# A change to a kernel

A Trainium2 kernel in raw Bass. Each change is traced through the code before it is run; then its result is given, and at the end why.

## The inputs

From the reference program:

~~~python
D_MODEL = 1024
BATCH = 1
SEQ = 512
DEPTH = 1
CHUNK = 64
POOL_WIDTH = D_MODEL // 2
POOL_GROUPS = 4
POOL_GROUP_DIM = POOL_WIDTH // POOL_GROUPS
POOL_WINDOWS = (2, 4, 8, 16)
CONV_WIDTH = D_MODEL // 2
CONV_K = 31
D_FF = 4 * D_MODEL
IN_COLS = POOL_WIDTH + 2 * CONV_WIDTH + 2 * D_MODEL
EPS = 1e-6
DEPTH_2 = 2
N_A_LAYERS = DEPTH_2 // 2
N_B_LAYERS = DEPTH_2 - N_A_LAYERS
A_HEADS = 8
A_DK = 128
A_DV = 128
A_CONV = 4
A_CHUNK = 64
A_QK = A_HEADS * A_DK
A_V = A_HEADS * A_DV
A_IN = 2 * A_QK + 2 * A_V + 2 * A_HEADS
B_HEADS = 16
B_KV_HEADS = 4
B_GROUP = B_HEADS // B_KV_HEADS
B_DH = 64
B_WINDOW = 128
B_BLOCK = 128
FFN_DIM = 2816
FFN_CONV = 3
_drawn_inputs = setup_inputs
def setup_inputs(seed=0):
    out = dict(first_inputs(seed))
    for name, value in second_inputs(seed + 1).items():
        if name != "x":
            out[name + "_2"] = value
    return out
def setup_inputs(seed=0):
    import zlib
    import numpy as np
    out = dict(_drawn_inputs(seed))
    spreads = {}
    factors = {'conv_ln_b': 5.376,
     'a_onorm_2': 3.128,
     'kv_norm_2': 4.917,
     'kv_b_2': 5.575,
     'b_norm_2': 8.0,
     'b_b_q_2': 8.0,
     'b_b_o_2': 14.699,
     'f_conv_b_2': 4.492,
     'b_sinks_2': 8.0}
    for name, (base, spread) in spreads.items():
        noise = np.random.default_rng([zlib.crc32(name.encode()), seed]).standard_normal(out[name].shape)
        drawn = base * np.exp(spread * noise) if base else spread * noise
        out[name] = __import__('jax').numpy.asarray(drawn.astype(out[name].dtype))
    for name, factor in factors.items():
        out[name] = (out[name] * factor).astype(out[name].dtype)
    return out
~~~

## The kernel

This version passes the check below. Parts that the changes do not touch are left out, as marked.

~~~python
from contextlib import ExitStack
import numpy as np
import concourse.bass as bass
from concourse import mybir
from concourse.alu_op_type import AluOpType as ALU
ACT = mybir.ActivationFunctionType
F32 = mybir.dt.float32
F32R = mybir.dt.float32r
P = 128
T = 512
NCH = T // P
HT = T // 2
D = 1024
KT = D // P
EPS = 1e-6
CONV_K = 31
# ... lines 17 to 19 left out
SLOTS = 4
# ... lines 21 to 38 left out
U_END = U_FFN1 + sum(2 * g + 8 for g in MID_GROUPS)
_cols = {}
_n = 0
for _name, _width in (
    ("mix_pre", KT), ("mix_post", KT), ("mlp_pre", KT), ("mlp_post", KT), ("a_norm", KT), ("kv_norm", KT),
# ... lines 44 to 47 left out
):
    _cols[_name] = (_n, _width)
    _n += _width
NPAR = _n
# ... lines 52 to 61 left out
def build(nc, io):
    with ExitStack() as ctx:
# ... lines 64 to 68 left out
        so_far = {"one": 0, "sq": 0, "ss": 0, "hi": 0, "row": 0, "half": 0, "added": 0}
        for tag, squared, split in (("n0", 8, 8), ("ln", 4, 4), ("post0", 8, 0), ("n1", 8, 8), ("post1", 8, 0),
                                    ("na", 8, 8), ("nf0", 8, 8), ("kv", 8, 8), ("bn", 0, 8), ("n_f1", 8, 8),
                                    ("fin", 8, 0)):
            NORMS[tag] = dict(so_far)
            NORMS[tag]["R"] = so_far.get("R", 0)
            so_far["one"] += (squared > 0) + (tag in POST)
            so_far["row"] += (squared > 0 and tag != "n1") + (tag in POST)
            so_far["sq"] += squared + (tag in POST)
            so_far["half"] += tag in POST
            so_far["added"] += tag in POST and tag != "post0"
            so_far["ss"] += max(squared - (2 if tag in POST else 1), 0)
            so_far["hi"] += split
            so_far["R"] = NORMS[tag]["R"] + (tag in ("n0", "na", "nf0", "kv", "n_f1")) \
                + 2 * (tag in ("post0", "post1"))
        KINDS = {"hi": "hi", "lo": "hi", "sq": "sq", "ss": "ss", "sum": "one", "ms": "one", "rt": "one", "row": "row",
                 "R": "R", "half": "half", "added": "added"}
        FFN_STEPS = dict(half=2, pad=2, c0=44, tap=88, th=22, gate=22, prod=22, hi=22, lo=22)
        def shared(name):
            tag, _, kind = name.rpartition("_")
            if tag in NORMS and kind in KINDS:
                return "norm_" + kind, NORMS[tag][KINDS[kind]]
            if tag in ("f0", "f1") and kind in FFN_STEPS:
                return "ffn_" + kind, FFN_STEPS[kind] if tag == "f1" else 0
            return name, 0
        def S(name):
            name = shared(name)[0]
            if name not in sems:
                sems[name] = ctx.enter_context(nc.semaphore(name))
            return sems[name]
        X = sb("X", KT * T)
        pairA = (sb("A_hi", KT * T, F32R), sb("A_lo", KT * T, F32R))
        pairB = (sb("B_hi", KT * T, F32R), sb("B_lo", KT * T, F32R))
        Y = sb("Y", KT * T)
        raw = sb("w_raw", SLOTS * 1024)
        w_hi = sb("w_hi", SLOTS * 1024, F32R)
        w_lo = sb("w_lo", SLOTS * 1024, F32R)
        par = sb("par", NPAR)
# ... lines 107 to 119 left out
        ps = [ctx.enter_context(nc.psum_tensor(f"ps{b}", [P, 512], F32)) for b in range(8)]
        def par_col(name, k=0):
            c = _cols[name][0] + k
            return par[:, c:c + 1] if isinstance(c, int) else par[:, bass.ds(c, 1)]
        def tile(buf, m, n=1):
            return buf[:, m * T:(m + n) * T] if isinstance(m, int) else buf[:, bass.ds(m * T, n * T)]
# ... lines 126 to 158 left out
        def count(name, n):
            return n + CREDIT.get(name, 0) + shared(name)[1]
        def credit(eng, *names):
            for name in names:
                eng.sem_inc(S(name), CREDIT[name])
# ... lines 164 to 166 left out
        def split_hi(act, r, s):
            act.wait_ge(S(f"raw_in{s}"), 16 * (r + 1))
            act.wait_ge(S(f"unit_done{s}"), count(f"unit_done{s}", r))
            c = slice(s * 1024, (s + 1) * 1024)
            nc.scalar.activation(w_hi[:, c], raw[:, c], ACT.Copy).then_inc(S(f"w_hi{s}"), 1)
        def split_lo(dve, r, s):
            dve.wait_ge(S(f"w_hi{s}"), count(f"w_hi{s}", r + 1))
            c = slice(s * 1024, (s + 1) * 1024)
            nc.vector.tensor_tensor(w_lo[:, c], raw[:, c], w_hi[:, c].bitcast(F32), ALU.subtract)\
                .then_inc(S(f"w_lo{s}"), 1)
        def split_lo_half(dve, r, s, part):
            if part == 0:
                dve.wait_ge(S(f"w_hi{s}"), count(f"w_hi{s}", r + 1))
            c = slice(s * 1024 + part * 512, s * 1024 + (part + 1) * 512)
            last = nc.vector.tensor_tensor(w_lo[:, c], raw[:, c], w_hi[:, c].bitcast(F32), ALU.subtract)
            if part:
                last.then_inc(S(f"w_lo{s}"), 1)
        def split_lo_pool(pool, r, s):
            pool.wait_ge(S(f"w_hi{s}"), count(f"w_hi{s}", r + 1))
            c = slice(s * 1024, (s + 1) * 1024)
            nc.gpsimd.tensor_tensor(w_lo[:, c], raw[:, c], w_hi[:, c].bitcast(F32), ALU.subtract)\
                .then_inc(S(f"w_lo{s}"), 1)
        def ahead(eng, split, r, k):
            split(eng, r + (k + LEAD) // SLOTS, (k + LEAD) % SLOTS)
        def unit_wait(pe, r, s):
            pe.wait_ge(S(f"w_hi{s}"), count(f"w_hi{s}", r + 1))
            pe.wait_ge(S(f"w_lo{s}"), count(f"w_lo{s}", r + 1))
            pe.wait_ge(S(f"evac{(s + 2) % SLOTS}"), count(f"evac{(s + 2) % SLOTS}", r + 1 if s >= 2 else r))
        def blocks(pe, bank, s, pair, first, n, at=0, wait=None):
            for k in range(n):
                if wait:
                    wait(k)
# ... lines 199 to 204 left out
        def part_blocks(pe, bank, s, pair, first, end, total=KT, wait=None):
            for k in range(first, end):
                if wait:
                    wait(k)
                c = slice(s * 1024 + k * P, s * 1024 + (k + 1) * P)
                hi, lo = tile(pair[0], k), tile(pair[1], k)
                pe.matmul(ps[bank][:], w_hi[:, c], hi, start=k == 0, stop=False)
                pe.matmul(ps[bank][:], w_hi[:, c], lo, start=False, stop=False)
                last = pe.matmul(ps[bank][:], w_lo[:, c], hi, start=False, stop=k == total - 1)
            return last
        def two_units(pe, r, pair, wait, late, n=KT):
            for s in range(2):
                unit_wait(pe, r, s)
                part_blocks(pe, s, s, pair, 0, n - late, n, wait)
            for s in range(2):
                part_blocks(pe, s, s, pair, n - late, n, n, wait).then_inc(S(f"unit_done{s}"), 1)
        def open_bank(s, spare):
            return s if s < 2 else spare + s - 2
        def open_segment(pe, r, s, pair, first, end, wait, spare):
            if first == 0:
                pe.wait_ge(S(f"w_hi{s}"), count(f"w_hi{s}", r + 1))
                pe.wait_ge(S(f"w_lo{s}"), count(f"w_lo{s}", r + 1))
                if s < 2:
                    pe.wait_ge(S(f"evac{s + 2}"), count(f"evac{s + 2}", r))
            last = part_blocks(pe, open_bank(s, spare), s, pair, first, end, KT, wait)
            if end == KT:
                last.then_inc(S(f"unit_done{s}"), 1)
        def open_hi(pe, r, s, pair, k, spare):
            if k == 0:
                pe.wait_ge(S(f"w_hi{s}"), count(f"w_hi{s}", r + 1))
                pe.wait_ge(S(f"w_lo{s}"), count(f"w_lo{s}", r + 1))
                if s < 2:
                    pe.wait_ge(S(f"evac{s + 2}"), count(f"evac{s + 2}", r))
            c = slice(s * 1024 + k * P, s * 1024 + (k + 1) * P)
            out = ps[open_bank(s, spare)][:]
            pe.matmul(out, w_hi[:, c], tile(pair[0], k), start=k == 0, stop=False)
            pe.matmul(out, w_lo[:, c], tile(pair[0], k), start=False, stop=False)
        def open_lo(pe, s, pair, k, spare):
            c = slice(s * 1024 + k * P, s * 1024 + (k + 1) * P)
            last = pe.matmul(ps[open_bank(s, spare)][:], w_hi[:, c], tile(pair[1], k), start=False, stop=k == KT - 1)
            if k == KT - 1:
                last.then_inc(S(f"unit_done{s}"), 1)
        def open_row(pe, tag):
# ... lines 248 to 271 stand in the diff
                pe.wait_ge(S(tag + "_hi"), count(tag + "_hi", k + 1))
                for s in range(3):
                    open_hi(pe, r, s, pair, k, spare)
                pe.wait_ge(S(tag + "_lo"), count(tag + "_lo", k + 1))
                for s in range(3):
                    open_lo(pe, s, pair, k, spare)
            token_sums(pe, tag, KT, 2)
            open_segment(pe, r, 3, pair, 0, KT, wait, spare)
        def open_late(pe, r, pair, tag, spare, late=2):
            wait = pair_wait(tag)(pe)
            for s in range(3):
                open_segment(pe, r, s, pair, 0, KT - late, wait, spare)
            token_sums(pe, tag, KT, 2)
            for s in range(3):
                open_segment(pe, r, s, pair, KT - late, KT, wait, spare)
            open_row(pe, tag)
            open_segment(pe, r, 3, pair, 0, KT, wait, spare)
        def unit_after_opening(pe, r, s, pair):
            pe.wait_ge(S(f"w_hi{s}"), count(f"w_hi{s}", r + 1))
            pe.wait_ge(S(f"w_lo{s}"), count(f"w_lo{s}", r + 1))
            pe.wait_ge(S(f"evac{s}"), count(f"evac{s}", r))
            blocks(pe, s % 2, s, pair, 0, KT).then_inc(S(f"unit_done{s}"), 1)
        def unit(pe, r, s, pair, n=KT, wait=None):
            unit_wait(pe, r, s)
            blocks(pe, s % 2, s, pair, 0, n, wait=wait).then_inc(S(f"unit_done{s}"), 1)
# ... lines 297 to 343 stand in the diff
                nc.scalar.activation(part_of(R, side), part_of(ps[POST_BANKS[post][2][side]], side), ACT.Copy)                    .then_inc(S(post + "_R"), 1)
            for m in range(KT):
                if m == 0:
                    act.wait_ge(S(xtag), count(xtag, 1))
                    nc.scalar.activation(part_of(tile(pair[0], 0), 0), part_of(tile(X, 0), 0), ACT.Copy,
                                         scale=par_col(g, 0))
                    row_copy(0)
                    act.wait_ge(S(xtag), count(xtag, 3))
                    nc.scalar.activation(part_of(tile(pair[0], 0), 1), part_of(tile(X, 0), 1), ACT.Copy,
                                         scale=par_col(g, 0)).then_inc(S(tag + "_hi"), 1)
                    row_copy(1)
                else:
                    act.wait_ge(S(xtag), count(xtag, m + 3))
                    nc.scalar.activation(tile(pair[0], m), tile(X, m), ACT.Copy, scale=par_col(g, m))\
                        .then_inc(S(tag + "_hi"), 1)
                square(act, tag, m, tile(X, m))
        def square(act, tag, m, src, scale=1.0):
            if m > 1:
                act.wait_ge(S(tag + "_ss"), count(tag + "_ss", max(1, m - 2)))
            nc.scalar.activation(tile(SQ, m % 2), src, ACT.Square, scale=scale).then_inc(S(tag + "_sq"), 1)
        def part_of(ap, side):
            return ap[:, side * HT:(side + 1) * HT]
        def square_part(act, tag, side, src, scale=1.0):
            if side == 0:
                act.wait_ge(S(tag + "_ss"), count(tag + "_ss", KT - 3))
            nc.scalar.activation(part_of(tile(SQ, (KT - 1) % 2), side), src, ACT.Square, scale=scale)\
                .then_inc(S(tag + "_sq"), 1)
        def norm_lo(dve, tag, g, pair, m):
            dve.wait_ge(S(tag + "_hi"), count(tag + "_hi", m + 1))
            nc.vector.scalar_tensor_tensor(out=tile(pair[1], m), in0=tile(X, m), scalar=par_col(g, m),
                                           in1=tile(pair[0], m).bitcast(F32), op0=ALU.mult, op1=ALU.subtract)\
                .then_inc(S(tag + "_lo"), 1)
# ... lines 376 to 393 left out
        def token_sums(pe, tag, n, bank):
            pe.wait_ge(S(tag + "_ss"), count(tag + "_ss", n - 1))
            for c in range(NCH):
                last = pe.matmul(ps[bank][:, c:c + 1], SS[:, c * P:(c + 1) * P], ones[:, 0:1],
                                 start=c == 0, stop=c == NCH - 1)
            last.then_inc(S(tag + "_sum"), 1)
# ... lines 400 to 421 left out
        def side_blocks(pe, bank, pair, side, first, end, n):
            s = SLOTS - 1
            for k in range(first, end):
                c = slice(s * 1024 + k * P, s * 1024 + (k + 1) * P)
                hi, lo = part_of(tile(pair[0], k), side), part_of(tile(pair[1], k), side)
                out = part_of(ps[bank[side]], side)
                pe.matmul(out, w_hi[:, c], hi, start=k == 0, stop=False)
                pe.matmul(out, w_hi[:, c], lo, start=False, stop=False)
                last = pe.matmul(out, w_lo[:, c], hi, start=False, stop=k == n - 1)
# ... lines 431 to 433 left out
        def last_unit(pe, pair, tag, n=KT):
# ... lines 435 to 441 left out
            side_blocks(pe, out, pair, 1, n // 2, n, n).then_inc(S(f"unit_done{SLOTS - 1}"), 1)
# ... lines 443 to 453 left out
            spread(pe, tok[:, NCH:2 * NCH], rows[1], range(2, NCH)).then_inc(S(tag + "_row"), 1)
        def norm_row(act, tag, bank=2):
            act.wait_ge(S(tag + "_row"), count(tag + "_row", 1))
            nc.scalar.activation(R[:], ps[bank + 1][:], ACT.Copy).then_inc(S(tag + "_R"), 1)
        def pair_wait(tag):
            def wait(pe):
                def at(k):
                    pe.wait_ge(S(tag + "_hi"), count(tag + "_hi", k + 1))
                    pe.wait_ge(S(tag + "_lo"), count(tag + "_lo", k + 1))
# ... lines 463 to 469 stand in the diff
            nonlocal yo
            yo += n
            assert yo <= KT * T
            return Y[:, yo - n:yo]
        AU = [carve(T + APAD + 1) for _ in range(2)]
        AC = [carve(T) for _ in range(2)]
        AT = [carve(T) for _ in range(2)]
        KQ = carve(2 * T)
# ... lines 478 to 506 left out
        PER = dict(d_c0=3, d_tap=9, d_th=4, d_qkv=3, d_gate=1, d_sq=8, d_tr=2, d_trv=1, d_gb=16,
# ... lines 508 to 557 left out
        def delta_pe(pe, h, more):
            at = head_count(h)
            r = rnd(U_DELTA, h + 1)
            def out_part(s, first, end):
                if first == 0:
                    pe.wait_ge(S(f"w_hi{s}"), count(f"w_hi{s}", rnd(U_AOUT, 0) + 1))
                    pe.wait_ge(S(f"w_lo{s}"), count(f"w_lo{s}", rnd(U_AOUT, 0) + 1))
                    if s < 2:
                        pe.wait_ge(S(f"evac{s + 2}"), count(f"evac{s + 2}", rnd(U_AOUT, 0)))
                if first < KT - 1:
                    part_blocks(pe, open_bank(s, 4), s, pairB, first, min(end, KT - 1), wait=o_wait(pe))
            def part(s, first, n):
# ... lines 570 to 576 left out
                if first + n == KT:
                    last.then_inc(S(f"unit_done{s}"), 1)
# ... lines 579 to 707 left out
        def conv_c0(act, h, k):
            act.wait_ge(S(f"evac{k}"), count(f"evac{k}", rnd(U_DELTA, h) + 1))
            nc.scalar.activation(AC[k % 2], AU[k % 2][:, APAD:APAD + T], ACT.Copy,
                                 scale=half[:, bass.ds(8 + (k * 8 + h) * 4 + 3, 1)]).then_inc(S("d_c0"), 1)
# ... lines 712 to 722 left out
        def token_squares(act, at, name, ready, n, bank, sums, squares):
            act.wait_ge(S(ready), at(ready, n))
# ... lines 725 to 739 left out
        def token_scale(act, name, out, bank, scale):
            for c in range(NCH):
                nc.scalar.activation(chunk(out, c), chunk(ps[bank], c), ACT.Copy, scale=scale(c)).then_inc(S(name), 1)
        def delta_act(act, h, more):
# ... lines 744 to 759 left out
            for l in range(1, 6):
                for i in range(2):
                    n = 2 * (l - 1) + i + 1
                    act.wait_ge(S("d_ttr"), at("d_ttr", n))
                    if l < 5:
                        a.activation(pair64(TTC, i), ps[6 + i][:, 0:P], ACT.Copy).then_inc(S("d_ttc"), 1)
                    else:
                        for b in range(2):
                            half_ = slice(64 * b, 64 * b + 64)
                            a.activation(two(TTF[:, 2 * i * P:2 * (i + 1) * P])[half_, :, half_],
                                         two(ps[6 + i][:, 0:P])[half_], ACT.Copy).then_inc(S("d_ttc"), 1)
# ... lines 771 to 800 left out
            a.activation(tile(pairB[0], h), O2, ACT.Copy).then_inc(S("o_hi"), 1)
# ... lines 802 to 837 left out
        def delta_dve(dve, h, more):
# ... lines 839 to 848 left out
            for c in range(NCH):
# ... lines 850 to 855 left out
                if c % 2:
# ... lines 857 to 864 left out
                    v.tensor_tensor(two(pair64(TTC, i)), twice(ident64), x, ALU.subtract).then_inc(S("d_tt"), 1)
# ... lines 866 to 876 left out
            for l in range(1, 7):
# ... lines 878 to 896 left out
                for i in range(2):
                    dve.wait_ge(S("d_pt"), at("d_pt", 2 * l - 1 + i))
                    if l < 6:
                        t = columns(pair64(TC, i), l, 0)
                        v.tensor_tensor(t, t, columns(ps[6 + i][:, 0:P], l, 0), ALU.subtract).then_inc(S("d_tt"), 1)
# ... lines 902 to 977 left out
        def residual_act(act, base, tag, g, pair, end=False, opened=False, led=0):
            for i in range(2):
                for k in range(SLOTS):
# ... lines 981 to 995 left out
                    if g:
                        nc.scalar.activation(tile(pair[0], m), tile(X, m), ACT.Copy, scale=par_col(g, m))\
                            .then_inc(S(tag + "_hi"), 1)
                    square(act, tag, m, tile(X, m))
        def residual_dve(dve, base, tag, g, pair, bias=None, end=False, opened=False, led=0, banks=(0, 1, 0, 1)):
# ... lines 1001 to 1027 left out
        def hidden_rounds(eng, base, first, n, one_round, opened=1):
# ... lines 1029 to 1034 left out
        def hidden_segment(pe, r, s, pair, first, end, n, wait=None, fresh=False):
# ... lines 1036 to 1057 left out
        def ffn_pe(pe, L, base, inpair, mid, ntag, end=False):
# ... lines 1059 to 1073 left out
        def ffn_act(act, L, base, mid, ntag, next_tag, next_g, next_pair, end=False):
            t = f"f{L}"
            for up, down, first, n in ffn_bases(base):
                def one_round(i, begin):
                    for k in range(SLOTS):
# ... lines 1079 to 1101 left out
                        else:
                            act.wait_ge(S(t + "_prod"), count(t + "_prod", q + 1))
                            nc.scalar.activation(tile(mid[0], 2 * i + k // 2), PR[k // 2], ACT.Copy)\
                                .then_inc(S(t + "_hi"), 1)
# ... lines 1106 to 1112 left out
        def ffn_dve(dve, L, base, mid, ntag, next_tag, next_g, next_pair, end=False):
# ... lines 1114 to 1116 left out
            v.tensor_scalar(half[:, 104:170], par[:, c:c + 66], 0.5, None, ALU.mult).then_inc(S(t + "_half"), 1)
            v.tensor_scalar(half[:, 170:192], par[:, b:b + 22], 0.5, None, ALU.mult).then_inc(S(t + "_half"), 1)
# ... lines 1119 to 1126 left out
            for up, down, first, n in ffn_bases(base):
                def one_round(i, begin):
                    for k in range(SLOTS):
# ... lines 1130 to 1151 left out
                        if side:
                            dve.wait_ge(S(t + "_gate"), count(t + "_gate", q + 1))
                            dve.wait_ge(S(t + "_tap"), count(t + "_tap", 4 * q + 4))
                            if not begin:
                                dve.wait_ge(S(t + "_lo"), count(t + "_lo", q - 1))
# ... lines 1157 to 1169 left out
        def ffn_pool(pool, L, base, mid):
            t = f"f{L}"
            for up, down, first, n in ffn_bases(base):
                with pool.Fori(0, n // 2) as i:
                    for j in range(2):
                        pool.wait_ge(S(t + "_hi"), count(t + "_hi", first + 2 * i + j + 1))
                        nc.gpsimd.tensor_tensor(tile(mid[1], 2 * i + j), PR[j],
                                                    tile(mid[0], 2 * i + j).bitcast(F32), ALU.subtract)\
                                                        .then_inc(S(t + "_lo"), 1)
# ... lines 1179 to 1235 left out
        def attention_pe(pe):
# ... lines 1237 to 1246 left out
            def weights_wait(r, s):
                pe.wait_ge(S(f"w_hi{s}"), count(f"w_hi{s}", r + 1))
                pe.wait_ge(S(f"w_lo{s}"), count(f"w_lo{s}", r + 1))
            def part(m, first, end):
                s = m % SLOTS
                if m < KT:
# ... lines 1253 to 1262 left out
                    if end == KT:
                        last.then_inc(S(f"unit_done{s}"), 1)
                else:
# ... lines 1266 to 1271 left out
                    part_blocks(pe, s, s, pairA, first, end, wait=wait_o)
# ... lines 1273 to 1292 left out
            for s in range(3):
                part_blocks(pe, s, s, pairA, KT - 2, KT, wait=wait_o).then_inc(S(f"unit_done{s}"), 1)
            part(KT + 3, 0, KT - 2)
            part_blocks(pe, 3, 3, pairA, KT - 2, KT, wait=wait_o).then_inc(S("unit_done3"), 1)
            for s in range(SLOTS):
                weights_wait(rnd(U_BO, 1), s)
                pe.wait_ge(S(f"evac{s}"), count(f"evac{s}", rnd(U_BO, 1)))
                blocks(pe, s, s, pairA, 0, KT).then_inc(S(f"unit_done{s}"), 1)
        def attention_act(act):
# ... lines 1302 to 1310 left out
            for m in range(2):
                act.wait_ge(S("v_tr"), count("v_tr", m + 1))
                a.activation(VA_T[m], ps[4 + m][:], ACT.Copy).then_inc(S("v_t"), 1)
# ... lines 1314 to 1335 left out
            for t in range(KT):
# ... lines 1337 to 1343 left out
                a.activation(tile(pairA[0], t), ps[VBANK][:], ACT.Copy).then_inc(S("t_hi"), 1)
            residual_act(act, U_BO, "n_f1", "f_norm1", pairB, led=2)
        def attention_dve(dve):
# ... lines 1347 to 1369 left out
            def q_tile(t):
# ... lines 1371 to 1375 left out
                v.tensor_scalar(QT[t % 2], AW, par_col("b_q", t), 0.125, ALU.add, ALU.mult).then_inc(S("q_t"), 1)
# ... lines 1377 to 1385 left out
            def maxima(t, e):
# ... lines 1387 to 1389 left out
                v.tensor_reduce(mx, sc3(t, e), mybir.AxisListType.X, ALU.max).then_inc(S("s_mx"), 1)
# ... lines 1391 to 1440 left out
        def second_block_pe(pe):
# ... lines 1442 to 1458 left out
            open_segment(pe, rnd(U_DELTA, 0), 2, pairA, 0, 3, wait_na, 4)
# ... lines 1460 to 1463 left out
            open_segment(pe, rnd(U_DELTA, 0), 2, pairA, 3, 6, wait_na, 4)
            open_row(pe, "na")
            open_segment(pe, rnd(U_DELTA, 0), 2, pairA, 6, KT, wait_na, 4)
            open_segment(pe, rnd(U_DELTA, 0), 3, pairA, 0, KT, wait_na, 4)
# ... lines 1468 to 1482 left out
            part_blocks(pe, 0, 0, pairA, 4, KT).then_inc(S("unit_done0"), 1)
# ... lines 1484 to 1488 left out
            for s in range(SLOTS):
                part_blocks(pe, open_bank(s, 4), s, pairB, KT - 1, KT, wait=o_wait(pe)).then_inc(S(f"unit_done{s}"), 1)
# ... lines 1491 to 1496 left out
        def second_block_act(act):
            a = nc.scalar
            act.wait_ge(S("row_in"), 32)
            a.activation(TW[0], tailw, ACT.Copy).then_inc(S("pw_hi"), 1)
# ... lines 1501 to 1508 left out
            a.activation(Z2, Z1, ACT.Exp, scale=-1.0).then_inc(S("g_act"), 1)
            a.activation(BETA, BETA, ACT.Tanh, scale=0.5).then_inc(S("g_act"), 1)
# ... lines 1511 to 1518 left out
            a.activation(DT, ps[2][:], ACT.Copy).then_inc(S("d_gb"), 16)
            a.activation(EGC, ps[6][:, 64:64 + HC], ACT.Exp).then_inc(S("g_done"), 1)
            a.activation(EGL, ps[6][:, 128:128 + HC], ACT.Exp).then_inc(S("g_done"), 1)
            a.activation(NGC, ps[6][:, 64:64 + HC], ACT.Copy, scale=-1.0).then_inc(S("g_done"), 1)
            a.activation(GROW[0:HC, :], ps[7][0:HC, 0:P], ACT.Copy).then_inc(S("g_act"), 1)
            act.wait_ge(S("g_act"), count("g_act", 5))
            act.dma_start(gc_rows.rearrange("h (c t) -> (h c) t", c=NCH), GROW[0:HC, :]).then_inc(S("gc_out"), 16)
# ... lines 1526 to 1534 left out
            act.wait_ge(S("gc_out"), count("gc_out", 16))
# ... lines 1536 to 1542 left out
        def second_block_dve(dve):
# ... lines 1544 to 1610 left out
            last_tile = tile(X, KT - 1)
# ... lines 1612 to 1622 left out
            for side in range(2):
                dve.wait_ge(S("fin_row"), count("fin_row", side + 1))
                for m in range(KT):
                    if side == 0 and m == 2:
                        token_mean_part(dve, "fin", D, 1)
                    x = part_of(tile(X, m), side)
                    v.scalar_tensor_tensor(out=x, in0=x, scalar=par_col("final", m), in1=part_of(ps[POST_BANKS["fin"][2][side]], side),
                                           op0=ALU.mult, op1=ALU.mult).then_inc(S("final"), 1)
        def second_block_pool(pool):
# ... lines 1632 to 1640 left out
            token_rsqrt(pool, "kv")
            for m in range(2, 4 + KT):
                if m > 3:
                    pool.wait_ge(S("s_n"), count("s_n", 8 * (m - 4) + 8))
                split_lo_pool(pool, rnd(U_Q, m // SLOTS), m % SLOTS)
            sum_squares(pool, "n_f1", KT)
            token_rsqrt(pool, "n_f1")
            ffn_pool(pool, 1, U_FFN1, pairA)
            sum_squares(pool, "fin", KT)
# ... lines 1650 to 1659 stand in the diff
            sp.dma_start(pwraw, io["pw"]).then_inc(S("pw_in"), 16)
            with sp.Fori(1, U_END // SLOTS) as r:
                for s in range(SLOTS):
                    sp.wait_ge(S(f"w_lo{s}"), count(f"w_lo{s}", r))
                    sp.dma_start(raw[:, s * 1024:(s + 1) * 1024],
                                 io["ws"][bass.ds(r * SLOTS + s, 1)].rearrange("a p n -> p (a n)"))\
                        .then_inc(S(f"raw_in{s}"), 16)
            for side in range(2):
                for m in range(0, KT, 2):
                    sp.wait_ge(S("final"), count("final", side * KT + m + 2))
                    sp.dma_start(io["out"][:, m * T:(m + 2) * T].rearrange("p (m t) -> p m t", m=2)[:, :, side * HT:(side + 1) * HT],
                                 tile(X, m, 2).rearrange("p (m t) -> p m t", m=2)[:, :, side * HT:(side + 1) * HT])\
                        .then_inc(S("out"), 16)
            sp.wait_ge(S("out"), 16 * KT)
        @block.tensor
        def _(pe):
            credit(pe, *(f"unit_done{s}" for s in range(SLOTS)))
            pe.wait_ge(S("const"), count("const", 2))
            keep_warm(pe, 19)
            def glu_round(i, first):
                if first:
                    open_loaded(pe, rnd(U_GLU, i), pairA, "n0", 6)
                    return
                for s in range(SLOTS):
                    (unit_after_opening if s < 2 else unit)(pe, rnd(U_GLU, i), s, pairA)
            glu_round(0, True)
# ... lines 1686 to 1691 left out
            def mix(g):
# ... lines 1693 to 1695 left out
                c = slice(g * P, (g + 1) * P)
# ... lines 1697 to 1715 left out
            def branch(s, half_, first, wait=None):
                return blocks(pe, s % 2 + 2 * half_, s, pairB, first, 4, 4 * half_, wait=wait)
            pe.wait_ge(S("mixed_lo"), count("mixed_lo", 4))
            for s in range(SLOTS):
# ... lines 1720 to 1726 left out
                branch(s, 1, 4).then_inc(S(f"unit_done{s}"), 1)
            for s in range(SLOTS):
                unit_wait(pe, rnd(U_BRANCH, 1), s)
                branch(s, 0, 0, pair_wait("ln")(pe))
                branch(s, 1, 0).then_inc(S(f"unit_done{s}"), 1)
# ... lines 1732 to 1755 left out
            mlp_group(3, False, True)
            unit_wait(pe, rnd(U_MLP, 15), SLOTS - 1)
            last_unit(pe, pairB, "post1")
            norm_pe(pe, "post1")
            keep_warm(pe, 8)
            second_block_pe(pe)
        @block.scalar
        def _(act):
            act.wait_ge(S("const"), count("const", 2))
# ... lines 1765 to 1770 stand in the diff
                        ahead(act, split_hi, rnd(U_GLU, i), k)
                    norm_row(act, "n0")
                for k in range(SLOTS):
                    if not first:
                        ahead(act, split_hi, rnd(U_GLU, i), k)
                    if k % 2:
                        act.wait_ge(S(f"evac{k}"), count(f"evac{k}", rnd(U_GLU, i) + 1))
                        nc.scalar.activation(TH, TG[:, 0:T], ACT.Tanh, scale=0.5).then_inc(S("glu_th"), 1)
            def conv_first(j):
# ... lines 1780 to 1782 left out
                nc.scalar.activation(ps[4 + j][:], VP[:, j * VPW + CONV_K - 1:j * VPW + CONV_K - 1 + T], ACT.Identity,
                                     scale=par_col("conv_w", j * CONV_K + CONV_K - 1), bias=par_col("conv_b", j))\
# ... lines 1785 to 1787 left out
            nc.scalar.activation(pw[0][:], pwraw, ACT.Copy).then_inc(S("pw_hi"), 1)
# ... lines 1789 to 1791 left out
            for k in range(SLOTS):
                ahead(act, split_hi, rnd(U_POOL, 0), k)
                if k < 2:
                    conv_first(2 + k)
            def gate_tanh(i, k):
                act.wait_ge(S(f"evac{k}"), count(f"evac{k}", rnd(U_GATE, i) + 1))
                nc.scalar.activation(SG[:, (4 * i + k) * T:(4 * i + k + 1) * T], TG[:, (k % 2) * T:(k % 2 + 1) * T],
                                     ACT.Tanh, scale=0.5).then_inc(S("gate_th"), 1)
            def pooled_hi(g):
                act.wait_ge(S("pooled"), count("pooled", g + 1))
                nc.scalar.activation(tile(pairB[0], g), PO[g], ACT.Copy).then_inc(S("pooled_hi"), 1)
            def mixed_hi(g):
                act.wait_ge(S("mix_done"), count("mix_done", g + 1))
                nc.scalar.activation(tile(pairB[0], 4 + g), ps[2 + g % 2][:], ACT.Copy,
                                     scale=par_col("pool_scale", g)).then_inc(S("mixed_hi"), 1)
            for i in range(4):
                for k in range(SLOTS):
                    ahead(act, split_hi, rnd(U_GATE, i), k)
# ... lines 1810 to 1823 left out
            def ln_hi(j):
                act.wait_ge(S("ln_z"), count("ln_z", j + 1))
                nc.scalar.activation(tile(pairB[0], j), tile(CV, j), ACT.Copy).then_inc(S("ln_hi"), 1)
            for j in range(4):
# ... lines 1828 to 1830 left out
                nc.scalar.activation(TG[:, (j % 2) * T:(j % 2 + 1) * T], tile(CV, j), ACT.Identity,
                                     scale=half[:, j:j + 1], bias=half[:, 4 + j:5 + j]).then_inc(S("ln_y"), 1)
# ... lines 1833 to 1847 left out
            act.dma_start(X[:], io["xT"]).then_inc(S("x_back"), 16)
            act.wait_ge(S("br_lo"), count("br_lo", 8))
            for i in range(2):
                for k in range(SLOTS):
# ... lines 1852 to 1854 left out
                    if m == KT - 1:
                        act.wait_ge(S("post0_half"), count("post0_half", 1))
                        for side in range(2):
# ... lines 1858 to 1860 left out
                            last = nc.scalar.activation(part_of(tile(Y, m), side), part_of(ps[POST_BANKS["post0"][0][side]], side), ACT.Copy,
                                                        scale=0.5)
# ... lines 1863 to 1865 left out
                    nc.scalar.activation(tile(Y, m), ps[k % 2][:], ACT.Copy, scale=0.5).then_inc(S(f"evac{k}"), 1)
# ... lines 1867 to 1875 left out
            def mlp_group(g, first, last):
                for i in range(2):
                    for k in range(SLOTS):
                        r = rnd(U_MLP, g * 4 + i)
                        opened = first and i == 0
                        if not opened:
                            ahead(act, split_hi, r, k)
# ... lines 1883 to 1885 left out
                        bank = open_bank(k, 6) if opened else k % 2
# ... lines 1887 to 1889 left out
                        nc.scalar.activation(tile(pairB[0], 4 * i + k), MS[:, (k % 2) * T:(k % 2 + 1) * T], ACT.Copy)\
                            .then_inc(S("mlp_hi"), 1)
                for i in range(2):
                    for k in range(SLOTS):
                        ahead(act, split_hi, rnd(U_MLP, g * 4 + 2 + i), k)
# ... lines 1895 to 1899 left out
                        elif last:
# ... lines 1901 to 1905 left out
            mlp_group(3, False, True)
            second_block_act(act)
        @block.vector
        def _(dve):
            v = nc.vector
            credit(dve, *(f"evac{s}" for s in range(SLOTS)))
            credit(dve, "mlp_sq", "t_lo", "d_o1", "d_o2")
            v.memset(ones[:], 1.0).then_inc(S("const"), 1)
            v.memset(mhalf[:, 0:NCH], -0.5)
# ... lines 1915 to 1926 stand in the diff
            def glu_round(i, first):
                for k in range(SLOTS):
                    r = rnd(U_GLU, i)
                    if not first:
                        ahead(dve, split_lo, r, k)
                    bank = open_bank(k, 6) if first else k % 2
                    n = 2 * i + k // 2
                    if k % 2 == 0:
                        if first and k == 0:
# ... lines 1936 to 1947 left out
            def conv_tap(n):
# ... lines 1949 to 1954 left out
                end = t == CONV_K - 2
                v.scalar_tensor_tensor(out=tile(CV, j) if end else ps[4 + j][:], in0=x,
                                       scalar=par_col("conv_w", j * CONV_K + t), in1=ps[4 + j][:],
                                       op0=ALU.mult, op1=ALU.add).then_inc(S("conv_out" if end else "conv_step"), 1)
# ... lines 1959 to 1962 left out
            assert sum(STEP_TAPS.values()) == 4 * (CONV_K - 1)
# ... lines 1964 to 1968 left out
            v.tensor_tensor(pw[1][:], pwraw, pw[0][:].bitcast(F32), ALU.subtract).then_inc(S("pw_lo"), 1)
# ... lines 1970 to 2063 left out
            def add_normed(tag, xtag, g, next_tag, next_g, mean):
# ... lines 2065 to 2069 left out
                def added(m, of, n, tmp):
                    dve.wait_ge(S(tag + "_t"), count(tag + "_t", n))
                    v.tensor_tensor(of(tile(X, m)), of(tile(X, m)), tmp, ALU.add).then_inc(S(xtag), 1)
# ... lines 2073 to 2092 left out
            dve.wait_ge(S("x_back"), count("x_back", 16))
# ... lines 2094 to 2133 left out
            def post1_mean(side):
# ... lines 2135 to 2139 left out
                if side:
                    dve.wait_ge(S("pw_hi"), count("pw_hi", 2))
                    v.tensor_tensor(TW[1], tailw, TW[0].bitcast(F32), ALU.subtract).then_inc(S("pw_lo"), 1)
# ... lines 2143 to 2152 left out
        def _(pool):
# ... lines 2154 to 2158 left out
            pool.wait_ge(S("cst_in"), count("cst_in", 16))
            step = 0
            for g, window in enumerate(POOL_WINDOWS):
# ... lines 2162 to 2184 left out
                g_.tensor_tensor(PO[g], dst[:, 16:UPW], u[:, 16:UPW], ALU.subtract).then_inc(S("pooled"), 1)
# ... lines 2186 to 2190 left out
            for u in POOL_SPLIT_UNITS:
                r, s = u // SLOTS, u % SLOTS
                pool.wait_ge(S(f"w_hi{s}"), count(f"w_hi{s}", r + 1))
                c = slice(s * 1024, (s + 1) * 1024)
                g_.tensor_tensor(w_lo[:, c], raw[:, c], w_hi[:, c].bitcast(F32), ALU.subtract)\
                    .then_inc(S(f"w_lo{s}"), 1)
            sum_squares(pool, "ln", 4)
            token_rsqrt(pool, "ln")
            def lo_part(tag, m, src, dst, ready=None):
                pool.wait_ge(S(tag + "_hi"), count(tag + "_hi", ready if ready is not None else m + 1))
                g_.tensor_tensor(tile(dst[1], m), src, tile(dst[0], m).bitcast(F32), ALU.subtract)\
                    .then_inc(S(tag + "_lo"), 1)
# ... lines 2203 to 2217 left out
def _pack(inp):
    f = np.float32
    ws = np.zeros((U_END, P, 1024), f)
# ... lines 2221 to 2245 left out
        for part in range(4):
# ... lines 2247 to 2251 left out
        first = 0
# ... lines 2253 to 2273 left out
    par = np.zeros((P, NPAR), f)
# ... lines 2275 to 2315 left out
def kernel(**inputs):
# ... lines 2317 to 2320 left out
    io = {k: nc.dram_tensor("d_" + k, v.shape, F32, kind="ExternalInput").ap() for k, v in packed.items()}
    io["out"] = nc.dram_tensor("d_out", (P, KT * T), F32, kind="ExternalOutput").ap()
# ... lines 2323 to 2326 left out
~~~

## The check

Each version is built for the chip and then run in the instruction-level simulator with its race detector on. The run must end, and the outputs must be finite and agree with the reference within bounds. A version can fail by a data race, a semaphore race, a deadlock, NaN or inf, wrong values, a read of memory that it has not written, or a refusal by the build. The simulator fills memory that was never written with NaN and refuses most reads of bytes that still belong to an earlier tile.

## Change 1, to the kernel above

~~~diff
--- before.py
+++ after.py
@@ -248,24 +248,28 @@
             pe.wait_ge(S(tag + "_rt"), count(tag + "_rt", 1))
             spread(pe, tok[:, NCH:2 * NCH], 3).then_inc(S(tag + "_row"), 1)
         def open_loaded(pe, r, pair, tag, spare):
+            for k in range(FIRST_TILES):
+                wait_first(pe, "first_hi", k)
+                pe.wait_ge(S(tag + "_hi"), count(tag + "_hi", k + 1))
+                for s in range(SLOTS):
+                    first_product(pe, s, w_hi, pair[0], k, spare)
+                wait_first(pe, "first_lo", k)
+                for s in range(SLOTS):
+                    first_product(pe, s, w_lo, pair[0], k, spare)
+                pe.wait_ge(S(tag + "_lo"), count(tag + "_lo", k + 1))
+                for s in range(SLOTS):
+                    first_product(pe, s, w_hi, pair[1], k, spare)
             wait = pair_wait(tag)(pe)
-            for q in range(4):
-                for s in range(q):
-                    if q == 2 and s < 2:
-                        pe.wait_ge(S(f"w_hi{s}"), count(f"w_hi{s}", r + 1))
-                        pe.wait_ge(S(f"w_lo{s}"), count(f"w_lo{s}", r + 1))
-                    open_segment(pe, r, s, pair, 2 * q, 2 * q + 2, wait, spare)
-                if q < 2:
-                    pe.wait_ge(S("early_hi"), count("early_hi", q + 1))
-                    pe.wait_ge(S("early_lo"), count("early_lo", q + 1))
-                    part_blocks(pe, open_bank(q, spare), q, pair, 0, 2 * q + 2, KT, wait)
-                elif q == 2:
-                    open_segment(pe, r, q, pair, 0, 2 * q + 2, wait, spare)
-            token_sums(pe, tag, KT, 2)
-            open_segment(pe, r, 3, pair, 0, KT - 4, wait, spare)
-            pe.wait_ge(S("cst_in"), count("cst_in", 16))
-            open_row(pe, tag)
-            open_segment(pe, r, 3, pair, KT - 4, KT, wait, spare)
+            for s in range(SLOTS):
+                pe.wait_ge(S(f"w_hi{s}"), count(f"w_hi{s}", r + 1))
+                pe.wait_ge(S(f"w_lo{s}"), count(f"w_lo{s}", r + 1))
+                if s == SLOTS - 1:
+                    token_sums(pe, tag, KT, 2)
+                    pe.wait_ge(S("cst_in"), count("cst_in", 16))
+                    part_blocks(pe, open_bank(s, spare), s, pair, FIRST_TILES, KT - 1, KT, wait)
+                    open_row(pe, tag)
+                part_blocks(pe, open_bank(s, spare), s, pair, KT - 1 if s == SLOTS - 1 else FIRST_TILES, KT, KT, wait)\
+                    .then_inc(S(f"unit_done{s}"), 1)
         def open_by_tile(pe, r, pair, tag, spare):
             wait = pair_wait(tag)(pe)
             for k in range(KT):
@@ -297,47 +301,83 @@
         def evac_wait(eng, r, s):
             eng.wait_ge(S(f"unit_done{s}"), count(f"unit_done{s}", r + 1))
         FIRST_SQ = [tile(SG, 1 + m) for m in range(KT)]
-        def early_half(s, part):
-            return slice(s * 1024 + part * 512, s * 1024 + (part + 1) * 512)
+        FIRST_TILES = 4
+        FIRST_PIECES = ((0, 1), (1, 2), (2, 4))
+        def wait_first(eng, name, k):
+            eng.wait_ge(S(name), count(name, [first <= k < end for first, end in FIRST_PIECES].index(True) + 1))
+        def blocks_of_all(ap, first, end):
+            return ap.rearrange("p (s n) -> p s n", s=SLOTS)[:, :, first * P:end * P]
+        def later_half(ap, s):
+            return ap[:, s * 1024 + FIRST_TILES * P:(s + 1) * 1024]
+        def first_product(pe, s, weights, part, k, spare):
+            pe.matmul(ps[open_bank(s, spare)][:], weights[:, s * 1024 + k * P:s * 1024 + (k + 1) * P], tile(part, k),
+                      start=k == 0 and weights is w_hi and part is pairA[0], stop=False)
         def first_norm_act(act):
+            def high(m):
+                x_loaded(act, m)
+                nc.scalar.activation(tile(pairA[0], m), tile(X, m), ACT.Copy, scale=par_col("mix_pre", m))\
+                    .then_inc(S("n0_hi"), 1)
             def squares(*tiles):
                 for m in tiles:
                     nc.scalar.activation(FIRST_SQ[m], tile(X, m), ACT.Square).then_inc(S("n0_sq"), 1)
-            for q in range(SLOTS):
-                x_loaded(act, 2 * q)
-                for m in (2 * q, 2 * q + 1):
-                    nc.scalar.activation(tile(pairA[0], m), tile(X, m), ACT.Copy, scale=par_col("mix_pre", m))\
-                        .then_inc(S("n0_hi"), 1)
-                if q < 2:
-                    act.wait_ge(S(f"raw_in{q}"), 16)
-                    for part, done in enumerate(("early_hi", f"w_hi{q}")):
-                        c = early_half(q, part)
-                        nc.scalar.activation(w_hi[:, c], raw[:, c], ACT.Copy).then_inc(S(done), 1)
-                else:
-                    split_hi(act, 0, q)
-                if q:
-                    squares(2 * q - 2, 2 * q - 1)
-            squares(KT - 2, KT - 1)
+            def weights_high(s):
+                act.wait_ge(S(f"raw_in{s}"), 16)
+                nc.scalar.activation(later_half(w_hi, s), later_half(raw, s), ACT.Copy).then_inc(S(f"w_hi{s}"), 1)
+            for i, (first, end) in enumerate(FIRST_PIECES):
+                for m in range(first, end):
+                    high(m)
+                act.wait_ge(S("w_first"), 16 * (i + 1))
+                nc.scalar.activation(blocks_of_all(w_hi, first, end), blocks_of_all(raw, first, end), ACT.Copy)\
+                    .then_inc(S("first_hi"), 1)
+            squares(0, 1)
+            high(4)
+            high(5)
+            squares(2)
+            high(6)
+            high(7)
+            weights_high(0)
+            squares(3, 4)
+            weights_high(1)
+            squares(5, 6)
+            weights_high(2)
+            squares(7)
+            weights_high(3)
         def first_low_parts(dve):
-            for q in range(SLOTS):
-                for m in (2 * q, 2 * q + 1):
-                    x_loaded(dve, m)
-                    norm_lo(dve, "n0", "mix_pre", pairA, m)
-                if q < 2:
-                    for part, (ready, done) in enumerate((("early_hi", "early_lo"), (f"w_hi{q}", f"w_lo{q}"))):
-                        dve.wait_ge(S(ready), count(ready, 1 if part else q + 1))
-                        c = early_half(q, part)
-                        nc.vector.tensor_tensor(w_lo[:, c], raw[:, c], w_hi[:, c].bitcast(F32), ALU.subtract)\
-                            .then_inc(S(done), 1)
-                else:
-                    split_lo(dve, 0, q)
-        def first_sum_squares(dve):
-            for m in range(1, KT):
+            def low(m):
+                x_loaded(dve, m)
+                norm_lo(dve, "n0", "mix_pre", pairA, m)
+            def added(m):
                 dve.wait_ge(S("n0_sq"), count("n0_sq", m + 1))
                 if m > 1:
                     dve.wait_ge(S("n0_ss"), count("n0_ss", m - 1))
                 nc.vector.tensor_tensor(SS[:], FIRST_SQ[0] if m == 1 else SS[:], FIRST_SQ[m], ALU.add)\
                     .then_inc(S("n0_ss"), 1)
+            def weights_low(s):
+                dve.wait_ge(S(f"w_hi{s}"), count(f"w_hi{s}", 1))
+                nc.vector.tensor_tensor(later_half(w_lo, s), later_half(raw, s), later_half(w_hi, s).bitcast(F32),
+                                        ALU.subtract).then_inc(S(f"w_lo{s}"), 1)
+            for i, (first, end) in enumerate(FIRST_PIECES):
+                for m in range(first, end):
+                    low(m)
+                dve.wait_ge(S("first_hi"), count("first_hi", i + 1))
+                nc.vector.tensor_tensor(blocks_of_all(w_lo, first, end), blocks_of_all(raw, first, end),
+                                        blocks_of_all(w_hi, first, end).bitcast(F32), ALU.subtract)\
+                    .then_inc(S("first_lo"), 1)
+            low(4)
+            low(5)
+            added(1)
+            low(6)
+            low(7)
+            weights_low(0)
+            added(2)
+            added(3)
+            weights_low(1)
+            added(4)
+            added(5)
+            weights_low(2)
+            added(6)
+            added(7)
+            weights_low(3)
         def norm_act(act, tag, g, pair, post, xtag):
             def row_copy(side):
                 act.wait_ge(S(xtag), count(xtag, 2 * side + 2))
@@ -463,7 +503,7 @@
                 return at
             return wait
         def x_loaded(eng, m):
-            eng.wait_ge(S(f"x_in{m // 2}"), 16)
+            eng.wait_ge(S("x_in"), 16 * (m + 1 if m < 2 else m // 2 + 2))
         o = 0
         yo = 0
         def carve_y(n):
@@ -1650,10 +1690,18 @@
             token_rsqrt_parts(pool, "fin")
         @block.sync
         def _(sp):
-            sp.dma_start(par[:], io["par"]).then_inc(S("par_in"), 16)
-            for q in range(SLOTS):
-                sp.dma_start(tile(X, 2 * q, 2), io["xT"][:, 2 * q * T:2 * (q + 1) * T]).then_inc(S(f"x_in{q}"), 16)
-                sp.dma_start(raw[:, q * 1024:(q + 1) * 1024], io["ws"][q]).then_inc(S(f"raw_in{q}"), 16)
+            c = _cols["mix_pre"][0]
+            sp.dma_start(par[:, c:c + KT], io["par"][:, c:c + KT]).then_inc(S("par_in"), 16)
+            for first, end in FIRST_PIECES:
+                sp.dma_start(tile(X, first, end - first), io["xT"][:, first * T:end * T]).then_inc(S("x_in"), 16)
+                sp.dma_start(blocks_of_all(raw[:], first, end), io["ws"][0:SLOTS, :, first * P:end * P]
+                             .rearrange("a p n -> p a n")).then_inc(S("w_first"), 16)
+            for m in range(FIRST_TILES, KT, 2):
+                sp.dma_start(tile(X, m, 2), io["xT"][:, m * T:(m + 2) * T]).then_inc(S("x_in"), 16)
+            for s in range(SLOTS):
+                sp.dma_start(later_half(raw, s), io["ws"][s][:, FIRST_TILES * P:KT * P]).then_inc(S(f"raw_in{s}"), 16)
+            c += KT
+            sp.dma_start(par[:, c:NPAR], io["par"][:, c:NPAR]).then_inc(S("par_in"), 16)
             sp.dma_start(cst[:], io["cst"]).then_inc(S("cst_in"), 16)
             sp.dma_start(rowp, io["row"].broadcast_to([P, 48])).then_inc(S("row_in"), 16)
             sp.dma_start(tailw, io["tail"]).then_inc(S("row_in"), 16)
@@ -1765,6 +1813,7 @@
             nc.scalar.activation(SS[:, 0:1], ones[:, 0:1], ACT.Copy)
             act.wait_ge(S("par_in"), count("par_in", 16))
             first_norm_act(act)
+            act.wait_ge(S("par_in"), count("par_in", 32))
             def glu_round(i, first):
                 if first:
                     for k in range(2, SLOTS):
@@ -1915,12 +1964,12 @@
             v.memset(mhalf[:, NCH:2 * NCH], 0.5).then_inc(S("const"), 1)
             v.memset(VP, 0.0).then_inc(S("zeros"), 1)
             dve.wait_ge(S("par_in"), count("par_in", 16))
+            first_low_parts(dve)
+            dve.wait_ge(S("par_in"), count("par_in", 32))
             def par_range(name, n):
                 return par[:, _cols[name][0]:_cols[name][0] + n]
             for at, name, n in ((0, "ln_g", 4), (4, "ln_b", 4), (8, "a_conv", 96)):
                 v.tensor_scalar(half[:, at:at + n], par_range(name, n), 0.5, None, ALU.mult).then_inc(S("halved"), 1)
-            first_low_parts(dve)
-            first_sum_squares(dve)
             token_mean(dve, "n0", 2, D)
             for k in range(2, SLOTS):
                 ahead(dve, split_lo, rnd(U_GLU, 0), k)
~~~

### Trace

1. Hunks in order.
- `open_loaded`: PE now takes k=0..3 through `first_product` into banks 0, 1, 6, 7, gated by `first_hi`, `first_lo`, `n0_hi` and `n0_lo`. The tail runs through `part_blocks`. The `evac` waits of `open_segment` are dropped here.
- First-norm helpers: `early_half` goes. `FIRST_TILES`, `FIRST_PIECES`, `wait_first`, `blocks_of_all` and `later_half` arrive. ACT and DVE orders are rewritten, touching `w_hi`, `w_lo`, `raw`, SG squares and SS.
- `x_loaded`: the four semaphores `x_in0..3` become one `x_in` with thresholds.
- Sync: `par` is loaded in two DMAs on `par_in`; X in five on `x_in`; the first weight blocks in three on `w_first`; later halves on `raw_in{s}`.
- ACT: a wait `par_in` 32 after `first_norm_act`.
- DVE: `first_low_parts` moves before the `halved` ops, which now wait for `par_in` 32.

2. PE accumulation. `start=k == 0 and weights is w_hi and part is pairA[0]`. For k=0, s=0 the first product is w_hi with pair[0], so start is true, and it is issued before the w_lo and pair[1] products of that bank. `pair` is `pairA` at the call, so the identity holds. k=1..3 never start. `part_blocks` from k=4 has start false and stop at k=7. Each bank (0, 1, 6, 7 with spare 6) has one opening matmul. Token sums use bank 2 and the row goes to bank 3, apart from these. The group arithmetic is complete: three products for each of eight k.

3. Is a bank entered before it is free? The removed waits were `evac{s + 2}` at r=0, a round in which only the DVE's credit could satisfy them. No evacuation precedes this opening, so nothing is lost. The banks used by `keep_warm` are not printed, but it is on PE too.

4. Piece index. `wait_first`: k=0 gives 1, k=1 gives 2, k=2 and 3 give 3. ACT increments `first_hi` once per piece, three times, and DVE does the same with `first_lo`. These are one-engine increments in FIFO order, so the values name their producers.

5. Weight coverage. Pieces (0,1), (1,2), (2,4) cover columns 0..511 of each 1024 slot through the `(s n)` view. `later_half` covers 512..1023. ACT converts both and DVE subtracts both. PE reads k=4..7 only after `w_hi{s}` and `w_lo{s}` at 1. The Fori reload of `raw` waits for `w_lo{s}` at 1, which DVE raises after all three first pieces in its own order, and each DVE piece waited for ACT's read. No early overwrite. Shapes are [128, 4, 128n] on both sides of the copy, legal SBUF operands. DVE's two inputs start in the same quadrant. `blocks_of_all(w_hi, ...)` calls `rearrange` on what `sb` returns without `[:]`; `sb` is left out, so this is not settled here.

6. Can the order deadlock? ACT waits only on DMAs. ACT squares: 0, 1, then 2, then 3, 4, then 5, 6, then 7. DVE `added(1)` needs 2 squares; `added(2)` and `added(3)` need 3 and 4; `added(7)` needs 8; all are posted without help from DVE. DVE `weights_low(3)` needs `w_hi3`, the last ACT item. PE waits for `w_lo3` before `token_sums`, and DVE reaches `token_mean` after `weights_low(3)`. `open_row` waits on statistics that follow the sums. No cycle appears. `n0_ss` reaches 7, as `token_sums` asks.

7. Threshold arithmetic of x. `16 * (m + 1 if m < 2 else m // 2 + 2)` gives 16, 32, 48, 48, 64, 64, 80, 80. DMAs on `x_in` in issue order: tile 0, tile 1, tiles 2-3, 4-5, 6-7. The numbers would be right if the DMAs completed in issue order. Does anything make them? SP issues `dma_start(tile(X, first, ...)).then_inc(S("x_in"), 16)` for all five with no `wait_ge` between. The Trainium skill, on DMA bandwidth and descriptors, states that completion is not FIFO per issuing engine and that two DMAs in flight on one semaphore let increments of the later fill the count of the earlier. So `x_in >= 16` before `high(0)` can be met by a mix of the tile 0 and tile 1 transfers. Nothing printed closes this.

8. Same question for weights. `act.wait_ge(S("w_first"), 16 * (i + 1))` for i=0 is 16, while three DMAs with 16 each are in flight. Piece 1's increments can meet the wait for piece 0, after which ACT reads blocks 0 of `raw` possibly unwritten. Only i=2 at 48 is a full total.

9. And `par_in`: ACT and DVE wait for 16, with the `c:NPAR` DMA later on the same semaphore and no wait on SP before its issue. The 16 can come from either. The wait at 32 is the full total and safe.

10. Contrast with the old code: `x_in{m // 2}` and `raw_in{q}` each had one DMA in flight, and `par_in` had one. The `raw_in{s}` loop remains sound, because its next DMA waits on `w_lo{s}`, which follows the previous landing. `row_in` has at least two DMAs, and its printed wait is 32. So the change introduces intermediate waits on shared DMA semaphores.

11. Moved `halved`: DVE writes `half` from `par` after 32, and ACT's other `par` reads follow its own 32 wait. `mix_pre` is the only column set needed earlier, and `_cols["mix_pre"][0]` is 0 with width 8, so the two DMAs cover 0..NPAR.

12. Weighing. Products, coverage and order hold. The fault is waits at 16, 32 and so on that increments of different unordered DMAs can meet, first at `par_in` 16 and then at `x_in` 16 and `w_first` 16. Stale reads follow only on some schedules, and the ambiguity on the semaphore should be reported first. The doubt is whether the simulator orders DMAs of one queue. Forecast: a semaphore race.

Verdict before the run: it fails with a semaphore race (chance of passing: 27 in 100).

### Result

The version failed with a semaphore race.

~~~text
SemaphoreRace: Activation (I-9947) waits for semaphore $101 x_in >= 16, which can be met by SP (I-53) (incremented it to 16) and also by SP (I-59) (incremented it to 64): on hardware the wait may pass after either.
~~~

## Trying a fix

Steps 7, 8 and 9 found this fault. The message shows it on `x_in`: ACT waits for 16, and SP's unordered DMAs I-53 and I-59 can each meet the wait. `w_first` and `par_in` share the slip. Each intermediate threshold needs a semaphore whose full total it waits for.

~~~diff
--- before.py
+++ after.py
@@ -327,5 +327,4 @@
                 for m in range(first, end):
                     high(m)
-                act.wait_ge(S("w_first"), 16 * (i + 1))
                 nc.scalar.activation(blocks_of_all(w_hi, first, end), blocks_of_all(raw, first, end), ACT.Copy)\
                     .then_inc(S("first_hi"), 1)
@@ -504,5 +503,9 @@
             return wait
         def x_loaded(eng, m):
-            eng.wait_ge(S("x_in"), 16 * (m + 1 if m < 2 else m // 2 + 2))
+            if m < FIRST_TILES:
+                i = [first <= m < end for first, end in FIRST_PIECES].index(True)
+                eng.wait_ge(S(f"first_in{i}"), 32 if i else 48)
+            else:
+                eng.wait_ge(S("x_in"), 32)
         o = 0
         yo = 0
@@ -1692,9 +1695,10 @@
         def _(sp):
             c = _cols["mix_pre"][0]
-            sp.dma_start(par[:, c:c + KT], io["par"][:, c:c + KT]).then_inc(S("par_in"), 16)
-            for first, end in FIRST_PIECES:
-                sp.dma_start(tile(X, first, end - first), io["xT"][:, first * T:end * T]).then_inc(S("x_in"), 16)
+            sp.dma_start(par[:, c:c + KT], io["par"][:, c:c + KT]).then_inc(S("first_in0"), 16)
+            for i, (first, end) in enumerate(FIRST_PIECES):
+                sp.dma_start(tile(X, first, end - first), io["xT"][:, first * T:end * T])\
+                    .then_inc(S(f"first_in{i}"), 16)
                 sp.dma_start(blocks_of_all(raw[:], first, end), io["ws"][0:SLOTS, :, first * P:end * P]
-                             .rearrange("a p n -> p a n")).then_inc(S("w_first"), 16)
+                             .rearrange("a p n -> p a n")).then_inc(S(f"first_in{i}"), 16)
             for m in range(FIRST_TILES, KT, 2):
                 sp.dma_start(tile(X, m, 2), io["xT"][:, m * T:(m + 2) * T]).then_inc(S("x_in"), 16)
@@ -1812,7 +1816,6 @@
             act.wait_ge(S("const"), count("const", 2))
             nc.scalar.activation(SS[:, 0:1], ones[:, 0:1], ACT.Copy)
+            first_norm_act(act)
             act.wait_ge(S("par_in"), count("par_in", 16))
-            first_norm_act(act)
-            act.wait_ge(S("par_in"), count("par_in", 32))
             def glu_round(i, first):
                 if first:
@@ -1964,7 +1967,6 @@
             v.memset(mhalf[:, NCH:2 * NCH], 0.5).then_inc(S("const"), 1)
             v.memset(VP, 0.0).then_inc(S("zeros"), 1)
+            first_low_parts(dve)
             dve.wait_ge(S("par_in"), count("par_in", 16))
-            first_low_parts(dve)
-            dve.wait_ge(S("par_in"), count("par_in", 32))
             def par_range(name, n):
                 return par[:, _cols[name][0]:_cols[name][0] + n]
~~~

`first_in0` totals 48 from the first parameters, X tile 0 and the first weight piece; `first_in1`, `first_in2` and `x_in` total 32, and `par_in` totals 16. Each printed wait on them takes the full total. With `first_hi` and `first_lo` these are seven semaphores, as many as the old opening used. Left-out waits on `par_in` at 16 would now cover the remaining columns. A fault elsewhere in the rewritten opening, hidden by the early message, is the main risk. Chance of passing: 77 in 100.

The patched version passed the check.

The run confirms that no fault remains that the check finds, with every hunk tested together; the patched version was not run on a chip. It cures the fault: each printed wait on these loads takes a full total. It gives up some overlap: ACT starts a piece's tiles only once its weights have landed too, and tile 4 waits for tiles 6-7. The remark on left-out waits on `par_in` is a guess.

## Why change 1 failed

The deciding rule is on the Trainium skill's DMA page: completion is not FIFO per issuing engine, and increments of a later DMA can fill an earlier one's count. So a chip would be harmed too: ACT could convert a tile that has not fully landed. Before the change, `x_in0` to `x_in3` had one load each and `par` came in one DMA, so every printed wait on them took a full total.

The trace in hindsight. The forecast was right. Step 7 decided it: five unordered DMAs on one semaphore with intermediate thresholds. Step 3 is false in "The removed waits were `evac{s + 2}` at r=0", as is step 1's line on dropped `evac` waits: the old `open_loaded` called `open_segment` with first 0 only for s = 2 and s = 3, and the wait needs `s < 2`, so none ran. Harmless. Step 12's "first at `par_in` 16" is not what was reported: the message names `x_in >= 16`. The result answers step 12's doubt for the pair it names: the checker does not order these two DMAs, both issued by SP. The `w_first` and `par_in` faults of steps 8 and 9 were not reported separately; the patched version has neither. Step 5 left `sb` open; the build got past it.

To carry over. When a change puts several DMAs issued without waits between them on one semaphore, check every wait below the full total: it may not show which data landed, while the full total, or one semaphore per load in flight, does.
